# A change to a kernel

A Trainium2 kernel in raw Bass. Each change is traced through the code before it is run; then its result is given, and at the end why.

## The inputs

From the reference program:

~~~python
D_MODEL = 1024
BATCH = 1
SEQ = 1024
DEPTH = 1
DEC_BATCH = 8
DEC_SEQ = 4
PAST_LEN = 512
PAGE_SIZE = 128
MIX_WIDTH = D_MODEL
GDN_WIDTH = MIX_WIDTH // 2
GDN_HEADS = 4
GDN_DK = GDN_WIDTH // GDN_HEADS
GDN_DV = GDN_WIDTH // GDN_HEADS
GDN_CONV = 4
GDN_CHUNK = 64
DIFF_WIDTH = MIX_WIDTH - GDN_WIDTH
DIFF_HEADS = 4
DIFF_DV = DIFF_WIDTH // DIFF_HEADS
DIFF_DQK = DIFF_DV // 2
Q_BLOCK = 128
D_FF = 2816
FFN_CONV = 3
EPS = 1e-6
COL_GDN_Z = 3 * GDN_WIDTH
COL_GDN_B = 4 * GDN_WIDTH
COL_GDN_A = COL_GDN_B + GDN_HEADS
COL_DIFF = COL_GDN_A + GDN_HEADS
IN_COLS = COL_DIFF + 3 * DIFF_WIDTH
kernel_name = 'hybrid_gdn_diffattn_step'
~~~

The reference program's inputs, by name, type and shape:

~~~text
x_prompt: float32 [1, 1024, 1024]
x_sample: float32 [8, 4, 1024]
state_gdn_conv: float32 [1, 8, 3, 1536]
state_gdn_S: float32 [1, 8, 4, 128, 128]
cache_k: float32 [1, 40, 128, 4, 128]
cache_v: float32 [1, 40, 128, 4, 128]
page_table: int32 [8, 4]
state_ffn_conv: float32 [1, 8, 2, 5632]
attn_norm_g: float32 [1, 1024]
w_in: float32 [1, 1024, 3592]
gdn_conv_w: float32 [1, 4, 1536]
gdn_A_log: float32 [1, 4]
gdn_dt_bias: float32 [1, 4]
gdn_out_norm_g: float32 [1, 128]
diff_q_norm_g: float32 [1, 64]
diff_k_norm_g: float32 [1, 64]
diff_lambda_q1: float32 [1, 64]
diff_lambda_k1: float32 [1, 64]
diff_lambda_q2: float32 [1, 64]
diff_lambda_k2: float32 [1, 64]
diff_subln_g: float32 [1, 128]
w_out: float32 [1, 1024, 1024]
ffn_norm_g: float32 [1, 1024]
w_up: float32 [1, 1024, 5632]
ffn_conv_w: float32 [1, 3, 5632]
ffn_conv_b: float32 [1, 5632]
w_down: float32 [1, 2816, 1024]
~~~

## The kernel

This version passes the check below. Parts that the changes do not touch are left out, as marked.

~~~python
import math
from contextlib import ExitStack
import concourse.bass as bass
from concourse import mybir
F32 = mybir.dt.float32
F32R = mybir.dt.float32r
BF16 = mybir.dt.bfloat16
I32 = mybir.dt.int32
ALU = mybir.AluOpType
ACT = mybir.ActivationFunctionType
AX = mybir.AxisListType
P = 128
D = 1024
KT = D // P
SEQ = 1024
NB = 8
NL = 4
NS = NB * NL
T = SEQ + NS
NG = 3
TG = T // NG
H = 4
DH = 128
HALF = 64
GW = H * DH
CG = 4
CF = 3
# ... lines 28 to 31 left out
PAGE = 128
NPG = 4
# ... lines 34 to 38 left out
NT = SEQ // P
CREDIT = 2
G_PAD, F_PAD = CG - 1, CF - 1
# ... lines 42 to 47 left out
def done(n):
    return n + 1 + CREDIT
# ... lines 50 to 53 left out
def over(ap, axis, shape):
    return ap.unsqueeze(axis).to_broadcast(shape)
# ... lines 56 to 73 left out
def hybrid_step(nc, i, o):
    held = []
    def sem(name):
        held.append(nc.alloc_semaphore(name=name))
        return held[-1]
# ... lines 79 to 88 left out
    c = {
        "ident": keep.sb("ident", [P, P]),
        "ones": keep.sb("ones", [P, P]),
        "cols": keep.sb("cols", [P, 2 * KT]),
# ... lines 93 to 95 left out
        "pages": keep.sb("pages", [1, NB * NPG], I32),
        "gtail": keep.sb("gtail", [P, 3 * H, G_TAIL]),
        "gcol": keep.sb("gcol", [P, 3 * H, NB * G_PAD + CG]),
# ... lines 99 to 103 left out
    x_hi = x_split.sb("x_hi", [P, KT, T], F32R)
    x_lo = x_split.sb("x_lo", [P, KT, T], F32R)
# ... lines 106 to 108 left out
    phase(norm_and_projection, i, o, c, feat, ba, x_hi, x_lo, x_scratch, z_scratch, z_out)
# ... lines 110 to 118 left out
    o_at = o_split.take(4 * 2 * KT * T)
    o_hi = o_split.at("o_hi", [P, KT, T], F32R, o_at)
    o_lo = o_split.at("o_lo", [P, KT, T], F32R, o_at + 4 * KT * T)
    c["free"] = o_split.top
# ... lines 123 to 130 stand in the diff
    return mm
def norm_and_projection(nc, i, o, c, feat, ba, x_hi, x_lo, x_scratch, z_scratch, z_out, sem):
    m = Memory(nc, c["free"], c["buf_at"])
    raw = [m.sb(f"win_raw{s}", [P, KT, P]) for s in range(2)]
    w_hi = [m.sb(f"win_hi{s}", [P, KT, P], F32R) for s in range(2)]
    w_lo = [m.sb(f"win_lo{s}", [P, KT, P], F32R) for s in range(2)]
# ... lines 137 to 150 left out
    sq_hi, sq_lo = ([[m.at(f"head_sq_{x}{z}{s}", [P, TG], F32R, at + 4 * TG * (2 * s + (x == "lo"))) for s in range(2)]
                     for z, at in enumerate((c["feat_at"] + 4 * T * (3 * H + 2), buf_at))] for x in ("hi", "lo"))
    root = [m.at(f"head_root{s}", [P, TG], F32, scale_at + 4 * TG * (2 + s)) for s in range(2)]
    rows = m.at("rows", [20, P], F32, scale_at)
    lam = m.at("lam", [P, 4, HALF], F32, scale_at + 4 * P)
    diag = [m.at(f"x_diag{s}", [P, P], F32, scale_at + 4 * P * (3 + s)) for s in range(2)]
# ... lines 157 to 159 left out
    rstd = m.sb("x_rstd", [P, NT + 1])
    flat = feat.rearrange("p a t -> p (a t)")
    x_in = [flat[:, t * D:(t + 1) * D] for t in range(NT + 1)]
    value = [flat[:, (NT + 1 + s) * D:(NT + 2 + s) * D].rearrange("p (k t) -> p k t", k=KT) for s in range(2)]
    squares = flat[:, (NT + 3) * D:(NT + 4) * D]
    xT = feat[:, 3 * H:5 * H, :]
    lam_prod = buf[:, 0, 0:2 * HALF].rearrange("p (x d) -> p x d", x=2)
    state_rows = buf[0:NB * G_PAD + CG, 2:4, 0:3 * GW // 2]
    tail_tok = [flat[0:G_TAIL, 3 * H * T + a * GW:3 * H * T + (a + 1) * GW] for a in range(3)]
    ba_T = feat[0:4 * H, 3 * H + 3, :]
    psum = [m.ps(f"proj{s}", [P, NG, 512]) for s in range(2)]
    small = m.ps("proj_small", [P, 2, 512])
    K0, V0, Q0, Z0 = 3 * H, 4 * H, 5 * H, 6 * H
    NTILE = 7 * H
# ... lines 174 to 184 stand in the diff
    split_hi, split_lo = sem("win_split_hi"), sem("win_split_lo")
    projected, evacuated = sem("win_projected"), sem("win_evacuated")
    state_put, tail_kept = sem("g_state_put"), sem("g_tail_kept")
    tap0, taps, tap_step = sem("g_tap0"), sem("g_taps"), sem("g_tap_step")
    pads = sem("g_pads")
    ba_loaded, ba_split, ba_projected, ba_kept, ba_turned, ba_put = (
        sem(f"ba_{x}") for x in ("loaded", "split", "projected", "kept", "turned", "put"))
# ... lines 192 to 195 left out
    sq_made, sq_hi_made, sq_lo_made, sq_summed, sq_rooted, root_inverted, normed = (
        sem(f"h_{x}") for x in ("sq_made", "sq_hi_made", "sq_lo_made", "sq_summed", "sq_rooted", "root_inverted", "normed"))
    w = i["w_in"][0].rearrange("(k p) n -> p k n", p=P)
    def rows_of(t):
# ... lines 200 to 205 stand in the diff
        if n < Q0:
            return COL_DIFF + 2 * GW + (n - V0) * P
        if n < Z0:
            return COL_DIFF + (n - Q0) * P
# ... lines 210 to 247 left out
    def pairs(eng, first, last, body):
        with eng.Fori(first // 2, last // 2) as it:
# ... lines 250 to 256 left out
                         tok[p % NTOK][:, :]).then_inc(tok_out[p % NTOK], 16)
        else:
            sp.dma_start(o[x + "_sample"].rearrange("a b l h d -> (a b l) (h d)"), tok[p % NTOK][0:NS, :]
                         ).then_inc(tok_out[p % NTOK], 16)
# ... lines 261 to 282 stand in the diff
                    load(2 * it + s, s, it * (2 * P) + s * P)
            for n in range(K0, NTILE):
                load(n, n % 2, column(n))
                if K0 + 4 <= n < K0 + 7:
                    a = n - K0 - 4
                    sp.wait_ge(tail_rows, a + 1)
                    sp.dma_start(o["gdn_conv_prompt"][0, 0, :, a * GW:(a + 1) * GW], tail_tok[a][0:G_PAD, :]).then_inc(tail_out, 16)
                    sp.dma_start(o["gdn_conv_sample"][0].rearrange("b r w -> (b r) w")[:, a * GW:(a + 1) * GW],
                                 tail_tok[a][G_PAD:G_TAIL, :]).then_inc(tail_out, 16)
# ... lines 292 to 305 left out
        def _(pool):
            pool.sem_inc(state_put, CREDIT)
            pool.sem_inc(tail_kept, CREDIT)
            pool.memset(c["ident"][:, :], 0.0).then_inc(consts_zero, 1)
            pool.memset(c["ones"][:, :], 1.0).then_inc(consts_zero, 1)
            pool.memset(c["eps"][:, :], D * EPS).then_inc(consts_zero, 1)
            pool.memset(head_eps[:, 0:1], EPS).then_inc(eps_put, 1)
            pool.memset(head_eps[:, 1:2], HALF * EPS).then_inc(eps_put, 1)
            pool.wait_ge(consts_zero, 3)
            pool.affine_select(out=c["ident"][:, :], in_=c["ident"][:, :], compare_op=ALU.not_equal, fill=1.0, base=0,
                               pattern=[[-1, P]], channel_multiplier=1).then_inc(consts, 1)
            for t in range(NT + 1):
                pool.wait_ge(x_hi_done, t + 1)
                n = rows_of(t)
                nc.gpsimd.tensor_tensor(x_lo[:, :, tokens(t)], value[t % 2][:, :, 0:n], r32(x_hi[:, :, tokens(t)]),
                                        ALU.subtract).then_inc(x_lo_done, 1)
            pool.wait_ge(state_turned, 1)
            pool.wait_ge(lam_step, 2)
            for s in range(2):
                pool.memset(pre[s][:, 0:G_PAD], 0.0).then_inc(pads, 1)
            pool.wait_ge(cols_kept, 6)
            def body(n, s):
                pool.wait_ge(taps, done(n - 2))
                nc.gpsimd.tensor_copy(samples(pre[s], G_SAMPLE, G_PAD, 0, G_PAD),
                                      c["gcol"][:, bass.ds(n, 1), 0:NB * G_PAD].rearrange("p o (b r) -> p (o b) r", r=G_PAD)
                                      ).then_inc(state_put, 1)
                pool.wait_ge(evacuated, done(n))
                nc.gpsimd.tensor_copy(c["gtail"][:, bass.ds(n, 1), 0:G_PAD], pre[s][:, SEQ:SEQ + G_PAD].unsqueeze(1))
                nc.gpsimd.tensor_copy(c["gtail"][:, bass.ds(n, 1), G_PAD:G_TAIL].rearrange("p o (b r) -> p (o b) r", r=G_PAD),
                                      samples(pre[s], G_SAMPLE, G_PAD, NL, G_PAD)).then_inc(tail_kept, 1)
# ... lines 336 to 358 left out
                pool.wait_ge(sq_hi_made, j + 1)
                nc.gpsimd.tensor_tensor(lo[:, :], sq[j % 2][:, :], r32(hi[:, :]), ALU.subtract).then_inc(sq_lo_made, 1)
            for j in range(NJ):
# ... lines 362 to 385 stand in the diff
            nc.scalar.preload_act_table(ACT.Sqrt)
            act.wait_ge(consts_zero, 3)
            def root_of(t):
                n = rows_of(t)
                act.wait_ge(x_loaded[t], 16)
                nc.scalar.activation(squares[0:n, :], x_in[t][0:n, :], ACT.Square, accum_out=square_sum[0:n, t:t + 1]
                                     ).then_inc(squared, 1)
# ... lines 393 to 401 stand in the diff
                act.wait_ge(projected, done(n - 2))
# ... lines 403 to 416 stand in the diff
            nc.scalar.activation(ba_w[:, :, 0:2 * H], ba_raw[:, :, :], ACT.Copy).then_inc(ba_split, 1)
            act.wait_ge(lam_step, 2)
            nc.scalar.activation(lam_sum[:, 2:4], lam_sum[:, 0:2], ACT.Exp).then_inc(lam_exp, 1)
            nc.scalar.preload_act_table(ACT.Silu)
            def drain_gdn(n, s):
                act.wait_ge(taps, done(n - 2))
                act.wait_ge(tail_kept, done(n - 2))
                nc.scalar.copy(pre[s][:, G_PAD:G_PAD + 2 * TG].rearrange("p (g t) -> p g t", g=2), psum[s][:, 0:2, 0:TG])
                nc.scalar.copy(pre[s][:, G_PAD + 2 * TG:G_SAMPLE], psum[s][:, 2, 0:TG - NS])
                nc.scalar.copy(samples(pre[s], G_SAMPLE, G_PAD, G_PAD, NL),
                               psum[s][:, 2, TG - NS:TG].rearrange("p (b l) -> p b l", b=NB)).then_inc(evacuated, 1)
                act.wait_ge(evacuated, done(n))
                act.wait_ge(state_put, done(n))
                nc.scalar.activation(acc[s][:, 0:G_OUT], pre[s][:, 0:G_OUT], ACT.Copy,
                                     scale=c["gcol"][:, bass.ds(n, 1), NB * G_PAD:NB * G_PAD + 1].rearrange("p o r -> p (o r)")
# ... lines 432 to 434 left out
                nc.scalar.activation(feat[:, bass.ds(n, 1), SEQ:T].rearrange("p o (b l) -> p (o b) l", b=NB),
                                     samples(acc[s], G_SAMPLE, G_PAD, 0, NL), ACT.Silu)
            def gdn_tile(n, s):
                act.wait_ge(projected, done(n))
# ... lines 439 to 441 left out
            act.wait_ge(cols_kept, 6)
            pairs(act, 0, K0, gdn_tile)
            def keep_ba(g):
# ... lines 445 to 447 left out
                nc.scalar.copy(ba_T[:, g * TG:(g + 1) * TG], small[0:4 * H, g % 2, 0:TG]).then_inc(ba_kept, 1)
# ... lines 449 to 455 left out
            def keep_rows(p):
# ... lines 457 to 460 left out
                nc.scalar.copy(tok[p % NTOK][0:n, :], small[0:n, bank("rows", p), :]).then_inc(tok_kept, 1)
            def gate_functions():
# ... lines 463 to 468 left out
                nc.scalar.activation(a_neg[:, :, :], a_neg[:, :, :], ACT.Ln, bias=c["ones"][:, 0:1], scale=1.0).then_inc(gate_act, 1)
                nc.scalar.preload_act_table(ACT.Sqrt)
            for n in range(K0, NTILE):
# ... lines 472 to 475 left out
                act.wait_ge(projected, done(n))
                if n + 2 < NTILE:
                    high(n + 2, s)
                if n < V0 or Q0 <= n < Z0:
# ... lines 480 to 484 left out
                    nc.scalar.copy(feat[:, t, :].rearrange("p (g t) -> p g t", g=NG), psum[s][:, :, 0:TG]).then_inc(evacuated, 1)
                elif n < Q0:
# ... lines 487 to 489 left out
                    nc.scalar.copy(buf[:, n - V0, 0:T].rearrange("p (g t) -> p g t", g=NG), psum[s][:, :, 0:TG]).then_inc(evacuated, 1)
                else:
# ... lines 492 to 495 left out
                    nc.scalar.copy(acc[s][:, 0:T].rearrange("p (g t) -> p g t", g=NG), psum[s][:, :, 0:TG]).then_inc(evacuated, 1)
# ... lines 497 to 508 left out
        def _(dve):
            dve.sem_inc(split_lo, CREDIT)
            dve.sem_inc(taps, CREDIT)
            dve.sem_inc(tap_step, 2 * CREDIT)
            def low(n, s):
# ... lines 514 to 585 stand in the diff
                                               accum_out=lam_sum[:, j:j + 1]).then_inc(lam_step, 1)
            dve.wait_ge(lam_exp, 1)
            nc.vector.tensor_tensor(c["neglam"][:, :], lam_sum[:, 3:4], lam_sum[:, 2:3], ALU.subtract).then_inc(lam_step, 1)
            dve.wait_ge(lam_step, 3)
            nc.vector.tensor_scalar(c["neglam"][:, :], c["neglam"][:, :], LAM_INIT, None, ALU.subtract)
            def gdn_tile(n, s):
                low(n + 2, s)
                dve.wait_ge(tap0, done(n))
                for j in range(1, CG):
                    if j >= 2:
                        dve.wait_ge(tap_step, 2 * n + (2 * CREDIT + j - 1))
                    ins = nc.vector.scalar_tensor_tensor(
                        out=acc[s][:, 0:G_OUT], in0=pre[s][:, j:j + G_OUT],
                        scalar=c["gcol"][:, bass.ds(n, 1), NB * G_PAD + j:NB * G_PAD + j + 1].rearrange("p o r -> p (o r)"),
                        in1=acc[s][:, 0:G_OUT], op0=ALU.mult, op1=ALU.add)
                    ins.then_inc(tap_step if j < CG - 1 else taps, 1)
            pairs(dve, 0, K0, gdn_tile)
            def keep_gates():
                turned = small[:, 1, 0:(NT + 1) * 4 * H].rearrange("p (t x c) -> p t x c", x=2, c=2 * H)
# ... lines 605 to 610 left out
            def keep_tail(a):
# ... lines 612 to 614 left out
                nc.vector.tensor_copy(tail_tok[a], small[0:G_TAIL, a % 2, :]).then_inc(tail_rows, 1)
            def gate_arguments():
# ... lines 617 to 619 left out
                bias = over(dt_bias[:, :], 1, [P, NT, H])
# ... lines 621 to 626 left out
            def log_decays():
# ... lines 628 to 631 left out
                nc.vector.scalar_tensor_tensor(out=ba[:, :, H:2 * H], in0=a_pos[:, :, :], scalar=-1.0,
                                               in1=over(a_log[:, :], 1, [P, NT + 1, H]), op0=ALU.mult, op1=ALU.mult)
# ... lines 634 to 641 left out
            for n in range(K0, NTILE):
                if n + 2 < NTILE:
                    low(n + 2, n % 2)
                if n == K0:
                    nc.vector.tensor_copy(ones_r[:, :], c["ones"][:, :]).then_inc(ones_put, 1)
                    nc.vector.tensor_scalar(halves_r[:, :], c["ones"][:, :], 0.0, None, ALU.mult).then_inc(ones_put, 1)
                    dve.wait_ge(ones_put, 2)
                    for x in range(2):
                        half = slice(x * HALF, (x + 1) * HALF)
                        nc.vector.tensor_copy(halves_r[half, half], c["ones"][half, half]).then_inc(ones_put, 1)
# ... lines 652 to 658 left out
                    log_decays()
                for at in ((n, 2), (n + 1, 0), (n + 1, 1)):
                    for j in jobs_in(*at):
                        head_scale(j)
# ... lines 663 to 726 stand in the diff
                for g in range(NG):
                    mm = project_group(nc, psum[s][:, g, 0:TG], g, w_hi[s], w_lo[s], x_hi, x_lo)
                mm.then_inc(projected, 1)
            pairs(pe, 2, K0, tile)
            def gates(g):
# ... lines 732 to 735 left out
                for k in range(KT):
                    for x in (x_hi, x_lo):
                        mm = nc.tensor.matmul(small[0:4 * H, g % 2, 0:TG], ba_w[:, k, :], x[:, k, g * TG:(g + 1) * TG],
                                              start=(k == 0 and x is x_hi), stop=(k == KT - 1 and x is x_lo))
                mm.then_inc(ba_projected, 1)
            def turn_gates():
                pe.wait_ge(ba_kept, NG)
                for t in range(NT + 1):
                    n = rows_of(t)
                    mm = nc.tensor.transpose(small[0:n, 1, t * 4 * H:(t + 1) * 4 * H], ba_T[:, tokens(t)],
                                             c["ident"][0:4 * H, 0:4 * H])
                mm.then_inc(ba_turned, 1)
            def turn_tail(a):
# ... lines 749 to 754 left out
                for j in range(4):
                    mm = nc.tensor.transpose(small[0:G_TAIL, a % 2, j * P:(j + 1) * P], c["gtail"][:, 4 * a + j, :], c["ident"][:, :])
                mm.then_inc(tail_turned, 1)
            def sum_squares(j):
# ... lines 759 to 766 left out
                nc.tensor.matmul(small[:, bank("job", j), 0:TG], summed[:, :], lo[:, :], start=False, stop=True).then_inc(sq_summed, 1)
            def turn_rows(p):
# ... lines 769 to 775 left out
                for h in range(H):
                    src = buf[:, h, tokens(t)] if p <= NT else feat[:, 4 * H + h, tokens(t)]
                    mm = nc.tensor.transpose(small[0:n, bank("rows", p), h * P:(h + 1) * P], src, c["ident"][:, :])
                mm.then_inc(tok_turned, 1)
            for n in range(K0, NTILE):
                s = n % 2
                pe.wait_ge(split_lo, done(n))
                pe.wait_ge(evacuated, done(n - 2))
                for g in range(NG):
                    mm = project_group(nc, psum[s][:, g, 0:TG], g, w_hi[s], w_lo[s], x_hi, x_lo)
                    if g == NG - 1:
                        mm.then_inc(projected, 1)
# ... lines 788 to 844 left out
def delta_and_attention(nc, i, o, c, feat, ba, key_in, at_scratch, dd_scratch, z_out, sem):
    m = Memory(nc, c["free"], c["limit"])
    W4 = [P, H, P]
    NE = 2
# ... lines 849 to 858 left out
    M = m.sb("c_M", [P, H * HALF])
# ... lines 860 to 880 left out
    scored, maxed, expd, inverted, weighted, scaled, mapped = (
        sem(f"a_{n}") for n in ("scored", "maxed", "expd", "inverted", "weighted", "scaled", "mapped"))
# ... lines 883 to 903 left out
    group_end, count = [], 0
# ... lines 905 to 923 left out
    def diagonal(scratch):
        return bass.AP(tensor=scratch.tensor, offset=scratch.offset,
                       ap=[[SB16 * (P + 1), H * NBLK], [P, SB16], [1, SB16]])
# ... lines 927 to 936 left out
    def cols(h, b, at=0):
# ... lines 938 to 956 left out
    with nc.Block() as block:
        @block.sync
        def _(sp):
# ... lines 960 to 964 left out
            for n in range(NC):
# ... lines 966 to 968 left out
                sp.dma_start(blk[:, :, :], diagonal(at_scratch[n % 2])).then_inc(blk_in, 16)
# ... lines 970 to 978 left out
                for x in range(2):
                    sp.dma_start(diagonal(dd_scratch[n % 2, x]), blk_X[:, x, :, :]).then_inc(blk_out, 16)
# ... lines 981 to 997 left out
        def _(pool):
# ... lines 999 to 1008 left out
            def block_inverse(n):
# ... lines 1010 to 1018 left out
                for j in range(SB16 - 1):
# ... lines 1020 to 1023 left out
                    nc.gpsimd.tensor_tensor(t, over(blk[:, j, j + 1:SB16], 2, [H * NBLK, r, w]),
                                            over(blk_X[:, 0, j, 0:w], 1, [H * NBLK, r, w]), ALU.mult).then_inc(blk_step, 1)
# ... lines 1026 to 1083 left out
                    mm = nc.tensor.matmul(chain[0][:, h * P:(h + 1) * P], beta(n)[:, h:h + 1].to_broadcast([P, P]), c["ident"][:, :],
                                          start=True, stop=True)
# ... lines 1086 to 1103 left out
                    mm = nc.tensor.transpose(side[:, h * P:(h + 1) * P], feat[:, H + h, toks(n)], c["ident"][:, :])
# ... lines 1105 to 1112 left out
                    mm = nc.tensor.transpose(side[:, h * P:(h + 1) * P], feat[:, 2 * H + h, toks(n)], c["ident"][:, :])
# ... lines 1114 to 1225 left out
                    mm = nc.tensor.transpose(turned_ps[:, j, :], e[a % NE][0][:, b * P:(b + 1) * P], c["ident"][:, :])
# ... lines 1227 to 1290 left out
        def _(act):
# ... lines 1292 to 1303 left out
            def exps(a, x):
                n = (units[a][1] + 1) * P
                act.wait_ge(maxed, 2 * a + x + 1)
                nc.scalar.activation(e[a % NE][x][:, 0:n], score[x][:, 0:n], ACT.Exp, bias=nmax[:, a % NE, x:x + 1],
                                     scale=1.0, accum_out=total[:, a % NE, x:x + 1]).then_inc(expd, 1)
# ... lines 1309 to 1320 left out
            def keep_M(n, level):
                act.wait_ge(M_done, NLV * n + level + 1)
                if level == 0:
                    ins = nc.scalar.copy(M[:, 0:H * 16], chain[0][:, 0:H * 16])
                else:
                    for rows in blocks_of(level):
                        kept = slice(0, H * (16 << level))
                        ins = nc.scalar.copy(M[second_half(rows), kept], chain[0][second_half(rows), kept])
                ins.then_inc(M_kept, 1)
# ... lines 1330 to 1369 left out
        def _(dve):
            def arguments(n):
# ... lines 1372 to 1377 left out
                for h in range(H):
                    ins = nc.vector.scalar_tensor_tensor(out=ET[:, h, :], in0=chain[0][:, h * P:(h + 1) * P], scalar=gcum[:, h:h + 1],
                                                         in1=far[:, :], op0=ALU.subtract, op1=ALU.add)
                ins.then_inc(arg_ready, 1)
# ... lines 1382 to 1396 left out
            def keys_by_token(n):
                dve.wait_ge(kt_done, n + 1)
                dve.wait_ge(beg_ready, n + 1)
                nc.vector.tensor_tensor(kbg[n % 2][:, :, :], heads(side[:, :]), over(beg[:, :], 2, W4), ALU.mult).then_inc(kbg_ready, 1)
                nc.vector.tensor_tensor(kdec[n % 2][:, :, :], heads(side[:, :]), ET[:, :, P - 1:P].to_broadcast(W4), ALU.mult
                                        ).then_inc(kdec_ready, 1)
            def values_by_token(n):
                dve.wait_ge(vt_done, n + 1)
                nc.vector.tensor_tensor(vb[n % 2][:, :, :], heads(side[:, :]), over(beta(n), 2, W4), ALU.mult).then_inc(vb_ready, 1)
            def extended(n, level):
                b = 16 << level
                dve.wait_ge(D_done, NLV * n + level + 1)
                for rows in lower_blocks(level):
                    at = rows if level == 0 else second_half(rows)
                    d = D(n)[at, :, first_half(rows)]
                    ins = nc.vector.tensor_tensor(d, d, heads(chain[1][at, 0:H * b]), ALU.subtract)
                if level < NLV - 1:
                    ins.then_inc(D_kept, 1)
                for rows in blocks_of(level):
                    d = DT(n)[first_half(rows), :, second_half(rows)]
                    ins = nc.vector.tensor_tensor(d, d, heads(chain[1][first_half(rows), H * HALF:H * HALF + H * b]), ALU.subtract)
                ins.then_inc(DT_kept, 1)
# ... lines 1419 to 1442 left out
            def difference(a):
# ... lines 1444 to 1446 left out
                nc.vector.reciprocal(inv[:, s, :], total[:, s, :]).then_inc(inverted, 1)
                dve.wait_ge(inverted, a + 1)
                nc.vector.tensor_scalar(e[s][0][:, 0:n], e[s][0][:, 0:n], inv[:, s, 0:1], None, ALU.mult).then_inc(scaled, 1)
                nc.vector.tensor_tensor(w2[:, s, 0:1], inv[:, s, 1:2], c["neglam"][:, :], ALU.mult).then_inc(weighted, 1)
                dve.wait_ge(scaled, a + 1)
# ... lines 1452 to 1491 left out
def sample_stage(nc, i, o, c, feat, ba, key_in, z_scratch, sem):
# ... lines 1493 to 1512 left out
    SB = NB // NBT
    RW = 2 * NL
    NR = H * RW
# ... lines 1516 to 1558 left out
    PE = {n: k + 1 for k, n in enumerate("first kv_turned A AA DT w vn qS o S0 S1 S2 S3 S4 S5 S6 S7 o_turned".split())}
# ... lines 1560 to 1567 left out
    scored, fresh_scored, masked, max_parts, maxed, expd, summed, inverse, weight, weighted, map_turned, map_kept, multiplied, out_kept, out_turned, out_added = (
        sem("p_" + n) for n in ("scored fresh_scored masked max_parts maxed expd summed inverse weight weighted map_turned "
# ... lines 1570 to 1572 left out
    squared, sq_summed, totalled, rooted, inverted, hi_done, lo_done, spread_done, normed, gated = (
        sem(f"o_{x}") for x in ("squared", "sq_summed", "totalled", "rooted", "inverted", "hi_done", "lo_done", "spread", "normed", "gated"))
    few_squared, few_summed, few_rooted, few_inverted, few_normed = (
        sem(f"o_few_{x}") for x in ("squared", "summed", "rooted", "inverted", "normed"))
# ... lines 1577 to 1585 left out
    def value(b, j):
# ... lines 1587 to 1600 left out
        h, half = head_and_half(x)
# ... lines 1602 to 1607 left out
    with nc.Block() as block:
# ... lines 1609 to 1628 left out
        def _(pool):
# ... lines 1630 to 1648 left out
            nc.gpsimd.tensor_tensor(row_g[:, :, :], over(up[:, :], 1, R), over(g_gate, 2, R), ALU.mult).then_inc(rows_ready, 1)
            nc.gpsimd.tensor_tensor(row_b[:, :, :], over(c["ident"][0:NS, 0:NS], 1, R), over(b_gate, 2, R), ALU.mult
                                    ).then_inc(rows_ready, 1)
# ... lines 1652 to 1659 left out
            for t in range(NBT):
                for x in range(2):
                    lo = x * HALF
                    dst = q_pad[t][lo:lo + HALF, :].rearrange("p (h s r) -> p h s r", h=H, s=SB)[:, :, :, x * NL:(x + 1) * NL]
                    src = feat[lo:lo + HALF, 3 * H:4 * H, SEQ + t * SB * NL:SEQ + (t + 1) * SB * NL]
                    ins = nc.gpsimd.tensor_copy(dst, src.rearrange("p h (s l) -> p h s l", s=SB))
                ins.then_inc(q_put, 1)
# ... lines 1667 to 1682 left out
            nc.gpsimd.tensor_copy(rows[:, :, 1, :], over(c["neglam"][0:1, 0:1], 2, [1, P // RW, NL])).then_inc(made, 1)
# ... lines 1684 to 1687 left out
            def load_values(b):
                for j in range(NPG):
                    src = load_page(pool, i, c, "cache_v", b, j)
                    if b < 4:
                        dst = feat[j:PAGE:NPG, H + 2 * b:H + 2 * b + 2, 0:SEQ]
                        pool.dma_start(dst, src.rearrange("p (a d) w -> p a (d w)", a=2)).then_inc(v_in[b], 16)
                    else:
                        pool.dma_start(val_wide[b - 4][j:PAGE:NPG, :, :], src).then_inc(v_in[b], 16)
# ... lines 1696 to 1699 left out
            for h in range(H):
                old = state[:, :, :].rearrange("p (b h) v -> p b h v", h=H)[:, :, h, :]
                last = e_row[:, h, :].rearrange("p (b l) -> p b l", b=NB)[:, :, NL - 1:NL]
# ... lines 1703 to 1713 left out
        def _(pe):
            def delta_first():
                pe.wait_ge(rows_ready, 2)
                ones = c["ones"][0:NS, :]
                for h in range(H):
                    nc.tensor.matmul(first_cols(AT_GB, 1)[mine(h), :], up[:, :], g_gate[:, h:h + 1], start=True, stop=True)
                    nc.tensor.matmul(first_cols(AT_GB + 1, 1)[mine(h), :], c["ident"][0:NS, 0:NS], b_gate[:, h:h + 1], start=True, stop=True)
# ... lines 1721 to 1732 left out
                        mm = nc.tensor.matmul(bank_b[mine(h), x * DH:(x + 1) * DH], rows[:, h, :], c["ident"][:, :], start=True, stop=True)
# ... lines 1734 to 1737 left out
                    mm = nc.tensor.matmul(bank_a[mine(h), 0:NS], AT[mine(h), :], c["ident"][mine(h), mine(h)], start=True, stop=True)
# ... lines 1739 to 1786 left out
                nc.tensor.transpose(bank_b[:, 0:P], o_rows[:, :], c["ident"][:, :]).then_inc(pe_done, 1)
            def sum_few(t):
                pe.wait_ge(few_squared, t + 1)
                nc.tensor.matmul(key_ps[t][:, 0:H * SB * NL], c["ones"][:, :], sq_few[t], start=True, stop=True).then_inc(few_summed, 1)
# ... lines 1791 to 1793 left out
                    nc.tensor.transpose(fresh_ps[1][:, t * NS:(t + 1) * NS], maskT[:, t, :], c["ident"][0:NS, 0:NS])
                nc.tensor.matmul(fresh_ps[0][:, 0:1], sign_row[:, :], c["ones"][0:1, 0:1], start=True, stop=True).then_inc(setup_ps, 1)
# ... lines 1796 to 1834 left out
                    nc.tensor.transpose(score[t][:, j * P:(j + 1) * P], e[t][:, j * PAGE:(j + 1) * PAGE], c["ident"][:, :])
                nc.tensor.transpose(fresh_ps[t][0:NS, 0:P], e[t][:, PAST:PAST + NS], c["ident"][:, :]).then_inc(map_turned, 1)
# ... lines 1837 to 1850 left out
                    mm = nc.tensor.transpose(fresh_ps[t][:, h * P:(h + 1) * P], out_rows[t][:, h * DH:(h + 1) * DH], c["ident"][:, :])
# ... lines 1852 to 2019 left out
        def _(dve):
# ... lines 2021 to 2030 left out
                nc.vector.tensor_reduce(out=fold[:, :], in_=c["ident"][:, :].rearrange("p (h t) -> p t h", h=H), axis=AX.X, op=ALU.add
                                        ).then_inc(dve_done, 1)
# ... lines 2033 to 2125 left out
            def add_rows(t):
                dve.wait_ge(out_turned, t + 1)
                for h in range(H):
                    own_rows = fresh_ps[t][:, h * P:(h + 1) * P].rearrange("p (s a x l) -> p s a l x", s=SB, x=2, l=NL)[:, :, h]
                    dst = feat[:, 3 * H + h, SEQ + t * SB * NL:SEQ + (t + 1) * SB * NL].rearrange("p (s l) -> p s l", l=NL)
# ... lines 2131 to 2134 left out
            def low(g):
                n = width(g)
                dve.wait_ge(hi_done, g + 1)
                nc.vector.tensor_tensor(roots_lo[g % 2][:, 0:n], roots[:, 0:n], r32(roots_hi[g % 2][:, 0:n]), ALU.subtract
                                        ).then_inc(lo_done, 1)
# ... lines 2140 to 2151 left out
                nc.vector.tensor_copy(spread_r[:, x * SET:(x + 1) * SET, :], over(c["ident"][:, x:P:NS], 2, [P, SET, P])
                                      ).then_inc(spread_made, 1)
# ... lines 2154 to 2203 left out
def output_and_mlp(nc, i, o, c, feat, o_hi, o_lo, o_at, feat_at, x_scratch, sem):
# ... lines 2205 to 2207 left out
    raw = [m.sb(f"w_raw{s}", [P, KT, P]) for s in range(2)]
    w_hi = [m.sb(f"w_hi{s}", [P, KT, P], F32R) for s in range(2)]
    w_lo = [m.sb(f"w_lo{s}", [P, KT, P], F32R) for s in range(2)]
# ... lines 2211 to 2213 left out
    rstd = m.sb("h_rstd", [P, T])
    rows = m.sb("f_rows", [NRW, Q * P])
    x_hi = m.at("h_hi", [P, KT, T], F32R, feat_at + 4 * 3 * H * T)
    low_at = [feat_at + 4 * k * T for k in range(4)] + [m.take(4 * T) for k in range(4)]
    x_lo = [m.at(f"h_lo{k}", [P, T], F32R, low_at[k]) for k in range(KT)]
# ... lines 2219 to 2236 left out
    loaded = [sem(f"w_loaded{s}") for s in range(2)]
    split_hi, split_lo = sem("w_split_hi"), sem("w_split_lo")
    unit_done, unit_kept = sem("unit_done"), sem("unit_kept")
    x_in, o_hi_done, o_lo_done = sem("x_in"), sem("w_o_hi_done"), sem("w_o_lo_done")
    squared, gathered, h_hi_done, h_lo_done = (sem(f"hn_{x}") for x in ("squared", "gathered", "hi_done", "lo_done"))
    totalled, rooted, inverted = (sem(f"hn_{x}") for x in ("totalled", "rooted", "inverted"))
    rows_in, rows_turned, rows_kept = sem("f_rows_in"), sem("f_rows_turned"), sem("f_rows_kept")
# ... lines 2244 to 2246 left out
    d_loaded, d_split_hi, d_split_lo, partial, summed = (sem(f"dn_{x}") for x in ("loaded", "split_hi", "split_lo", "partial", "summed"))
# ... lines 2248 to 2261 left out
    with nc.Block() as block:
# ... lines 2263 to 2334 left out
        def _(act):
# ... lines 2336 to 2363 left out
            def first_tap(it, k):
# ... lines 2365 to 2370 left out
                nc.scalar.activation(
                    acc[s][:, 0:F_OUT], pre[s][:, 0:F_OUT], ACT.Identity,
                    scale=col[:, bass.ds(j, 1), NB * F_PAD:NB * F_PAD + 1].rearrange("p o r -> p (o r)"),
# ... lines 2374 to 2420 left out
        def _(dve):
# ... lines 2422 to 2425 left out
            def low(n, s):
                dve.wait_ge(split_hi, done(n))
                nc.vector.tensor_tensor(w_lo[s][:, :, :], raw[s][:, :, :], r32(w_hi[s][:, :, :]), ALU.subtract).then_inc(split_lo, 1)
# ... lines 2429 to 2445 left out
                nc.vector.scalar_tensor_tensor(out=x_lo[n][:, :], in0=hT[:, n, :], scalar=c["cols"][:, KT + n:KT + n + 1],
                                               in1=r32(x_hi[:, n, :]), op0=ALU.mult, op1=ALU.subtract).then_inc(h_lo_done, 1)
# ... lines 2448 to 2573 left out
                    mm = nc.tensor.transpose(down[q][:, j * NRW:(j + 1) * NRW], rows[:, j * P:(j + 1) * P], c["ident"][0:NRW, 0:NRW])
# ... lines 2575 to 2601 left out
                        mm = nc.tensor.matmul(down[g][:, 0:TG], c["ones"][:, :], rstd[:, g * TG:(g + 1) * TG], start=True, stop=True)
# ... lines 2603 to 2648 left out
                    mm = nc.tensor.transpose(up[2 + q % 2][0:F_TAIL, j * P:(j + 1) * P], tail[:, 4 * q + j, :], c["ident"][:, :])
# ... lines 2650 to 2658 left out
                        mm = nc.tensor.transpose(up[2 + half][:, (n % 4) * P:(n % 4 + 1) * P], hT[:, t, n * P:(n + 1) * P], c["ident"][:, :])
# ... lines 2660 to 2683 left out
                    mm = nc.tensor.transpose(up[2 + half][0:NS, (t % 4) * P:(t % 4 + 1) * P], hT[:, t, SEQ:T], c["ident"][:, :])
# ... lines 2685 to 2694 left out
def kernel(**inputs):
# ... lines 2696 to 2700 left out
    arrays, ins, outs = {}, {}, {}
    for name in _INS:
        a = _np.ascontiguousarray(inputs[name])
        arrays[f"in_{name}"] = a
        ins[name] = nc.dram_tensor(f"in_{name}", a.shape, _mybir.dt.from_np(a.dtype), kind="ExternalInput").ap()
    for name, shape in _OUTS:
        outs[name] = nc.dram_tensor(f"out_{name}", shape, F32, kind="ExternalOutput").ap()
# ... lines 2708 to 2710 left out
~~~

## The check

Each version is built for the chip and then run in the instruction-level simulator with its race detector on. The run must end, and the outputs must be finite and agree with the reference within bounds. A version can fail by a data race, a semaphore race, a deadlock, NaN or inf, wrong values, a read of memory that it has not written, or a refusal by the build. The simulator fills memory that was never written with NaN and refuses most reads of bytes that still belong to an earlier tile. The race detector takes semaphore waits and drains, with what follows from them, as order. Queue order serves between TensorE's matmuls and transposes, except in the row-tile case below; on another engine it does not order a compute instruction's write after an earlier compute instruction's read, whatever the distance. It also counts as data races, when nothing orders them, two engines on one PSUM bank and 32-partition quadrant, reads included; two matmuls from different row tiles of one tiling mode into one bank and quadrant; and two Pool instructions in which different Q7 cores both read or both write the same 16 partitions, the cores being counted from each operand's start partition. A wait on an engine's compute instruction covers its earlier compute instructions. Most reads of SBUF or PSUM bytes last written under another tensor's name are refused, padding included.

## Change 1, to the kernel above

~~~diff
--- before.py
+++ after.py
@@ -123,8 +123,8 @@
     phase(output_and_mlp, i, o, c, feat, o_hi, o_lo, o_at, feat_at, x_scratch)
 def ln_rows(ap):
     return ap.rearrange("a (k p) -> (a k) p", p=P)
-def project_group(nc, out, g, w_hi, w_lo, x_hi, x_lo):
-    for k in range(KT):
+def project_group(nc, out, g, w_hi, w_lo, x_hi, x_lo, ks=range(KT)):
+    for k in ks:
         for i, (w, x) in enumerate(((w_hi, x_hi), (w_hi, x_lo), (w_lo, x_hi))):
             mm = nc.tensor.matmul(out, w[:, k, :], x[:, k, g * TG:(g + 1) * TG],
                                   start=(k == 0 and i == 0), stop=(k == KT - 1 and i == 2))
@@ -174,11 +174,11 @@
     NJ = 4 * H * NG
     NPIECE = 2 * (NT + 1)
     NR = NB * G_PAD + CG
-    params_in, x_loaded = sem("params_in"), [sem(f"x_loaded{t}") for t in range(NT + 1)]
+    rows_in, params_in, x_loaded = sem("rows_in"), sem("params_in"), [sem(f"x_loaded{t}") for t in range(NT + 1)]
     consts_zero, consts = sem("consts_zero"), sem("consts")
     rows_turned, state_turned, cols_kept = sem("rows_turned"), sem("state_turned"), sem("cols_kept")
     squared, rooted, inverted, diag_made = (sem(f"x_{n}") for n in ("squared", "rooted", "inverted", "diag_made"))
-    scaled, valued, x_hi_done, x_lo_done = (sem(f"x_{n}") for n in ("scaled", "valued", "hi_done", "lo_done"))
+    broadcast, valued, x_hi_done, x_lo_done = (sem(f"x_{n}") for n in ("broadcast", "valued", "hi_done", "lo_done"))
     raw_turned, raw_kept, scratch_out = sem("x_raw_turned"), sem("x_raw_kept"), sem("x_scratch_out")
     lam_step, lam_exp = sem("lam_step"), sem("lam_exp")
     loaded = [sem(f"win_loaded{s}") for s in range(2)]
@@ -200,6 +200,8 @@
         return P if t < NT else NS
     def tokens(t):
         return slice(t * P, t * P + rows_of(t))
+    def raw_bank(t, half):
+        return psum[half][:, 2 - t % 2, :]
     def column(n):
         if n < V0:
             return COL_DIFF + GW + (n - K0) * P
@@ -261,22 +263,38 @@
     with nc.Block() as block:
         @block.sync
         def _(sp):
+            def parameters(count, pairs_of):
+                for dst, src in pairs_of:
+                    sp.dma_start(dst, src).then_inc(count, 16)
             for t in range(NT):
                 sp.dma_start(x_in[t], i["x_prompt"][0, t * P:(t + 1) * P, :]).then_inc(x_loaded[t], 16)
+                if t == 0:
+                    parameters(rows_in, ((rows[0:KT, :], ln_rows(i["attn_norm_g"])), (rows[KT:2 * KT, :], ln_rows(i["ffn_norm_g"]))))
+                if t == 1:
+                    parameters(rows_in, (
+                        (rows[16:17, :], i["gdn_out_norm_g"]), (rows[17:18, :], i["diff_subln_g"]),
+                        (rows[18:19, 0:HALF], i["diff_q_norm_g"]), (rows[18:19, HALF:P], i["diff_q_norm_g"]),
+                        (rows[19:20, 0:HALF], i["diff_k_norm_g"]), (rows[19:20, HALF:P], i["diff_k_norm_g"])))
                 if t == 3:
                     sp.dma_start(raw[0][:, :, :], w[:, :, 0:P]).then_inc(loaded[0], 16)
+                    parameters(params_in, (
+                        (state_rows[0:NB * G_PAD, :, :], i["state_gdn_conv"].rearrange("a b r (x w) -> (a b r) x w", x=2)),
+                        (state_rows[NB * G_PAD:NR, :, :], i["gdn_conv_w"].rearrange("a r (x w) -> (a r) x w", x=2))))
                 if t == 5:
                     sp.dma_start(raw[1][:, :, :], w[:, :, P:2 * P]).then_inc(loaded[1], 16)
             sp.dma_start(x_in[NT][0:NS, :], i["x_sample"].rearrange("b l d -> (b l) d")).then_inc(x_loaded[NT], 16)
             sp.dma_start(ba_raw[:, :, :], w[:, :, COL_BA:COL_DIFF]).then_inc(ba_loaded, 16)
             sp.dma_start(dt_bias[:, :], i["gdn_dt_bias"].to_broadcast([P, H])).then_inc(rate_in, 16)
             sp.dma_start(a_log[:, :], i["gdn_A_log"].to_broadcast([P, H])).then_inc(rate_in, 16)
+            for x, name in enumerate(("diff_lambda_q1", "diff_lambda_k1", "diff_lambda_q2", "diff_lambda_k2")):
+                sp.dma_start(lam[:, x, :], i[name].to_broadcast([P, HALF])).then_inc(params_in, 16)
+            sp.dma_start(c["pages"][:, :], i["page_table"].rearrange("(o b) n -> o (b n)", o=1)).then_inc(params_in, 16)
             def load(n, s, col):
                 sp.wait_ge(split_lo, done(n - 2))
                 sp.dma_start(raw[s][:, :, :], w[:, :, bass.ds(col, P)]).then_inc(loaded[s], 16)
             for s in range(2):
                 load(2 + s, s, (2 + s) * P)
-            sp.wait_ge(raw_kept, NT + 1)
+            sp.wait_ge(raw_kept, 2 * (NT + 1))
             sp.dma_start(x_scratch, xT).then_inc(scratch_out, 16)
             with sp.Fori(2, K0 // 2) as it:
                 for s in range(2):
@@ -362,24 +380,6 @@
                 square(j)
         @block.scalar
         def _(act):
-            for dst, src in (
-                (rows[0:KT, :], ln_rows(i["attn_norm_g"])),
-                (rows[KT:2 * KT, :], ln_rows(i["ffn_norm_g"])),
-                (rows[16:17, :], i["gdn_out_norm_g"]),
-                (rows[17:18, :], i["diff_subln_g"]),
-                (rows[18:19, 0:HALF], i["diff_q_norm_g"]),
-                (rows[18:19, HALF:P], i["diff_q_norm_g"]),
-                (rows[19:20, 0:HALF], i["diff_k_norm_g"]),
-                (rows[19:20, HALF:P], i["diff_k_norm_g"]),
-                (state_rows[0:NB * G_PAD, :, :], i["state_gdn_conv"].rearrange("a b r (x w) -> (a b r) x w", x=2)),
-                (state_rows[NB * G_PAD:NR, :, :], i["gdn_conv_w"].rearrange("a r (x w) -> (a r) x w", x=2)),
-                (lam[:, 0, :], i["diff_lambda_q1"].to_broadcast([P, HALF])),
-                (lam[:, 1, :], i["diff_lambda_k1"].to_broadcast([P, HALF])),
-                (lam[:, 2, :], i["diff_lambda_q2"].to_broadcast([P, HALF])),
-                (lam[:, 3, :], i["diff_lambda_k2"].to_broadcast([P, HALF])),
-                (c["pages"][:, :], i["page_table"].rearrange("(o b) n -> o (b n)", o=1)),
-            ):
-                nc.scalar.dma_start(dst, src).then_inc(params_in, 16)
             act.sem_inc(split_hi, CREDIT)
             act.sem_inc(evacuated, CREDIT)
             act.sem_inc(tap0, CREDIT)
@@ -393,9 +393,16 @@
                 act.wait_ge(squared, t + 1)
                 nc.scalar.activation(rms[0:n, t:t + 1], square_sum[0:n, t:t + 1], ACT.Sqrt, bias=c["eps"][0:n, 0:1], scale=1.0
                                      ).then_inc(rooted, 1)
+            def diagonal(t):
+                n = rows_of(t)
+                act.wait_ge(inverted, t + 1)
+                if t >= 2:
+                    act.wait_ge(broadcast, t - 1)
+                nc.scalar.activation(diag[t % 2][0:n, 0:n], c["ident"][0:n, 0:n], ACT.Copy, scale=rstd[0:n, t:t + 1]
+                                     ).then_inc(diag_made, 1)
             def x_high(t):
                 n = rows_of(t)
-                act.wait_ge(valued, 2 * t + 2)
+                act.wait_ge(valued, t + 1)
                 nc.scalar.copy(x_hi[:, :, tokens(t)], value[t % 2][:, :, 0:n]).then_inc(x_hi_done, 1)
             def high(n, s):
                 act.wait_ge(loaded[s], high_loaded(n, s))
@@ -403,14 +410,20 @@
                 nc.scalar.activation(w_hi[s][:, :, :], raw[s][:, :, :], ACT.Copy).then_inc(split_hi, 1)
             def high_loaded(n, s):
                 return 8 * (n - s) + 16
-            for t in range(NT + 1):
+            def first_high(n):
+                act.wait_ge(loaded[n], 16)
+                nc.scalar.activation(w_hi[n][:, :, :], raw[n][:, :, :], ACT.Copy).then_inc(split_hi, 1)
+            root_of(0)
+            act.wait_ge(consts, 1)
+            diagonal(0)
+            root_of(1)
+            for t in range(2, NT + 1):
                 root_of(t)
-                if t >= 2:
-                    x_high(t - 2)
-                if t in (5, 6):
-                    nc_high = t - 5
-                    act.wait_ge(loaded[nc_high], 16)
-                    nc.scalar.activation(w_hi[nc_high][:, :, :], raw[nc_high][:, :, :], ACT.Copy).then_inc(split_hi, 1)
+                diagonal(t - 1)
+                x_high(t - 2)
+                if t in (3, 4):
+                    first_high(t - 3)
+            diagonal(NT)
             x_high(NT - 1)
             x_high(NT)
             act.wait_ge(ba_loaded, 16)
@@ -514,72 +527,47 @@
                 dve.wait_ge(split_hi, done(n))
                 nc.vector.tensor_tensor(w_lo[s][:, :, :], raw[s][:, :, :], r32(w_hi[s][:, :, :]),
                                         ALU.subtract).then_inc(split_lo, 1)
-            def diagonal(t):
+            def inverse(t):
                 n = rows_of(t)
                 dve.wait_ge(rooted, t + 1)
                 nc.vector.reciprocal(rstd[0:n, t:t + 1], rms[0:n, t:t + 1]).then_inc(inverted, 1)
-                dve.wait_ge(inverted, t + 1)
-                if t >= 2:
-                    dve.wait_ge(scaled, 2 * t - 2)
-                nc.vector.tensor_scalar(diag[t % 2][0:n, 0:n], c["ident"][0:n, 0:n], rstd[0:n, t:t + 1], None, ALU.mult
-                                        ).then_inc(diag_made, 1)
             def values(t):
                 n = rows_of(t)
+                dve.wait_ge(raw_kept, 2 * t + 2)
                 if t >= 2:
                     dve.wait_ge(x_lo_done, t - 1)
-                for half in range(2):
-                    ks = slice(half * 4, half * 4 + 4)
-                    dve.wait_ge(scaled, 2 * t + half + 1)
-                    nc.vector.tensor_tensor(value[t % 2][:, ks, 0:n], small[:, half, :].rearrange("p (k t) -> p k t", k=4)[:, :, 0:n],
-                                            over(c["cols"][:, ks], 2, [P, 4, n]), ALU.mult).then_inc(valued, 1)
+                dve.wait_ge(broadcast, t + 1)
+                for k in range(KT):
+                    ins = nc.vector.scalar_tensor_tensor(out=value[t % 2][:, k, 0:n], in0=xT[:, k, tokens(t)], scalar=c["cols"][:, k:k + 1],
+                                                         in1=small[:, t % 2, 0:n], op0=ALU.mult, op1=ALU.mult)
+                ins.then_inc(valued, 1)
             def keep_raw(t):
                 n = rows_of(t)
                 for half in range(2):
                     dve.wait_ge(raw_turned, 2 * t + half + 1)
-                    ins = nc.vector.tensor_copy(xT[:, half * 4:half * 4 + 4, tokens(t)],
-                                                psum[half][:, 2, :].rearrange("p (k t) -> p k t", k=4)[:, :, 0:n])
-                ins.then_inc(raw_kept, 1)
-            dve.wait_ge(consts, 1)
-            diagonal(0)
-            diagonal(1)
+                    nc.vector.tensor_copy(xT[:, half * 4:half * 4 + 4, tokens(t)],
+                                          raw_bank(t, half).rearrange("p (k t) -> p k t", k=4)[:, :, 0:n]).then_inc(raw_kept, 1)
+            keep_raw(0)
+            inverse(0)
             dve.wait_ge(rows_turned, 1)
             nc.vector.tensor_scalar(c["cols"][:, :], psum[0][:, 0, 0:2 * KT], D ** 0.5, None, ALU.mult).then_inc(cols_kept, 1)
             for j, scale in enumerate((DH ** 0.5, (1.0 - LAM_INIT) * DH ** 0.5, 1.0, HALF ** 0.5)):
                 nc.vector.tensor_scalar(c["gain"][:, j:j + 1], psum[0][:, 0, 2 * KT + j:2 * KT + j + 1], scale, None,
                                         ALU.mult).then_inc(cols_kept, 1)
             dve.wait_ge(cols_kept, 1)
-            values(0)
-            diagonal(2)
-            values(1)
-            diagonal(3)
-            dve.wait_ge(state_turned, 1)
-            nc.vector.tensor_copy(c["gcol"][:, :, :].rearrange("p a b -> p (a b)"), psum[1][:, 0, 0:3 * H * NR]).then_inc(cols_kept, 1)
-            values(2)
-            diagonal(4)
-            keep_raw(0)
-            values(3)
-            diagonal(5)
-            keep_raw(1)
-            values(4)
-            low(0, 0)
-            diagonal(6)
-            keep_raw(2)
-            values(5)
-            low(1, 1)
-            diagonal(7)
-            keep_raw(3)
-            values(6)
-            diagonal(8)
-            keep_raw(4)
-            values(7)
-            keep_raw(5)
-            values(8)
-            for t in range(6, NT + 1):
+            for t in range(1, NT + 1):
+                inverse(t)
                 keep_raw(t)
+                values(t - 1)
+                if t == 2:
+                    dve.wait_ge(state_turned, 1)
+                    nc.vector.tensor_copy(c["gcol"][:, :, :].rearrange("p a b -> p (a b)"), psum[1][:, 0, 0:3 * H * NR]).then_inc(cols_kept, 1)
+                if t in (3, 4):
+                    low(t - 3, t - 3)
+            values(NT)
             dve.wait_ge(ba_split, 1)
             nc.vector.tensor_tensor(ba_w[:, :, 2 * H:4 * H], ba_raw[:, :, :], r32(ba_w[:, :, 0:2 * H]), ALU.subtract).then_inc(ba_split, 1)
-            dve.wait_ge(params_in, 16 * 15)
-            dve.wait_ge(state_turned, 1)
+            dve.wait_ge(params_in, 16 * 7)
             for j in range(2):
                 nc.vector.tensor_tensor_reduce(out=lam_prod[:, j, :], in0=lam[:, 2 * j, :], in1=lam[:, 2 * j + 1, :], scale=1.0,
                                                scalar=0.0, op0=ALU.mult, op1=ALU.add,
@@ -663,64 +651,63 @@
         @block.tensor
         def _(pe):
             pe.sem_inc(projected, CREDIT)
-            def scale_turn(t):
+            def raw_turn(t):
+                n = rows_of(t)
+                pe.wait_ge(x_loaded[t], 16)
+                for half in range(2):
+                    if t >= 2:
+                        pe.wait_ge(raw_kept, 2 * t + half - 3)
+                    for j in range(4):
+                        k = 4 * half + j
+                        mm = nc.tensor.transpose(raw_bank(t, half)[:, j * P:j * P + n], x_in[t][0:n, k * P:(k + 1) * P],
+                                                 c["ident"][0:n, 0:n])
+                    mm.then_inc(raw_turned, 1)
+            def broadcast_root(t):
                 n = rows_of(t)
                 pe.wait_ge(diag_made, t + 1)
-                for half in range(2):
-                    if t >= 1:
-                        pe.wait_ge(valued, 2 * t + half - 1)
-                    for j in range(4):
-                        k = 4 * half + j
-                        mm = nc.tensor.matmul(small[:, half, j * P:j * P + n], x_in[t][0:n, k * P:(k + 1) * P], diag[t % 2][0:n, 0:n],
-                                              start=True, stop=True)
-                    mm.then_inc(scaled, 1)
-            def raw_turn(t):
-                n = rows_of(t)
-                if t >= 1:
-                    pe.wait_ge(raw_kept, t)
-                for half in range(2):
-                    for j in range(4):
-                        k = 4 * half + j
-                        mm = nc.tensor.transpose(psum[half][:, 2, j * P:j * P + n], x_in[t][0:n, k * P:(k + 1) * P],
-                                                 c["ident"][0:n, 0:n])
-                    mm.then_inc(raw_turned, 1)
-            def first_tiles(n, g, last_token_tile):
-                pe.wait_ge(split_lo, done(n))
-                pe.wait_ge(x_lo_done, last_token_tile + 1)
-                return project_group(nc, psum[n][:, g, 0:TG], g, w_hi[n], w_lo[n], x_hi, x_lo)
+                if t >= 2:
+                    pe.wait_ge(valued, t - 1)
+                nc.tensor.matmul(small[:, t % 2, 0:n], c["ones"][0:n, :], diag[t % 2][0:n, 0:n], start=True, stop=True
+                                 ).then_inc(broadcast, 1)
+            def first_tiles(n, g, last_token_tile, ks=range(KT)):
+                if ks.start == 0:
+                    pe.wait_ge(split_lo, done(n))
+                    pe.wait_ge(x_lo_done, last_token_tile + 1)
+                return project_group(nc, psum[n][:, g, 0:TG], g, w_hi[n], w_lo[n], x_hi, x_lo, ks)
             pe.wait_ge(consts, 1)
-            pe.wait_ge(params_in, 16 * 15)
+            raw_turn(0)
+            pe.wait_ge(rows_in, 16 * 8)
             nc.tensor.transpose(psum[0][:, 0, 0:20], rows[:, :], c["ident"][0:20, 0:20]).then_inc(rows_turned, 1)
-            scale_turn(0)
+            raw_turn(1)
+            broadcast_root(0)
+            raw_turn(2)
+            broadcast_root(1)
+            pe.wait_ge(params_in, 16 * 2)
             for j in range(3 * H):
                 half, at = j // (3 * H // 2), j % (3 * H // 2)
                 mm = nc.tensor.transpose(psum[1][:, 0, j * NR:(j + 1) * NR], state_rows[:, half, at * P:(at + 1) * P],
                                          c["ident"][0:NR, 0:NR])
             mm.then_inc(state_turned, 1)
-            scale_turn(1)
-            scale_turn(2)
-            raw_turn(0)
-            scale_turn(3)
-            raw_turn(1)
-            scale_turn(4)
+            raw_turn(3)
+            broadcast_root(2)
+            raw_turn(4)
+            broadcast_root(3)
+            raw_turn(5)
+            broadcast_root(4)
             pe.wait_ge(cols_kept, 6)
-            first_tiles(0, 0, 2)
-            raw_turn(2)
-            scale_turn(5)
-            first_tiles(1, 0, 2)
-            raw_turn(3)
-            scale_turn(6)
-            raw_turn(4)
-            scale_turn(7)
-            first_tiles(0, 1, 5)
-            raw_turn(5)
-            scale_turn(8)
-            first_tiles(1, 1, 5)
-            for t in range(6, NT + 1):
-                raw_turn(t)
-            pe.wait_ge(raw_kept, NT + 1)
-            first_tiles(0, 2, NT).then_inc(projected, 1)
-            first_tiles(1, 2, NT).then_inc(projected, 1)
+            for t in range(5, NT):
+                x = t - 5
+                first_tiles(x // 2, 0, 2, range(x % 2 * KT // 2, (x % 2 + 1) * KT // 2))
+                raw_turn(t + 1)
+                broadcast_root(t)
+            first_tiles(1, 0, 2, range(KT // 2, KT))
+            broadcast_root(NT)
+            pe.wait_ge(raw_kept, 2 * (NT + 1))
+            for g, last in ((1, 5), (2, NT)):
+                for n in range(2):
+                    mm = first_tiles(n, g, last)
+                    if g == 2:
+                        mm.then_inc(projected, 1)
             def tile(n, s):
                 pe.wait_ge(split_lo, done(n))
                 pe.wait_ge(evacuated, done(n - 2))
~~~

### Trace

1. The hunks in order.
 - `project_group` gains `ks`; the start and stop flags still test k against 0 and KT-1.
 - Semaphores: `rows_in` is new, and `scaled` becomes `broadcast`.
 - `raw_bank(t, half)` is `psum[half][:, 2 - t % 2, :]`: bank 2 for even t, bank 1 for odd t.
 - SP takes over the 15 parameter DMAs. Eight go on `rows_in` and seven on `params_in`. The `raw_kept` wait becomes 18.
 - ACT loses those DMAs and gains `diagonal`, `first_high` and a new loop. `x_high` waits for `valued` t+1.
 - DVE gets `inverse`, `values` reading `xT` and `small`, and `keep_raw` with one increment per half.
 - PE gets `raw_turn` on two banks, `broadcast_root` and split `first_tiles`.

2. Raw banks. `raw_turn(t)` waits `raw_kept >= 2 * t + half - 3`. At t=2 this is 1 and 2, which are `keep_raw(0)` halves 0 and 1, the last readers of bank 2. At t=3 it is 3 and 4 (tile 1, bank 1). At t=8 it is 13 and 14 (tile 6, bank 2). Bank 0 of `psum[0]` holds the turned rows and bank 0 of `psum[1]` the turned state; neither is a raw bank. `first_tiles` with g=0 writes bank 0 after `cols_kept` 6, which covers both evacuations. With g=1 and 2 it comes after `raw_kept` 18. No bank meets two engines.

3. `small` and `diag`. `broadcast_root(t)` writes bank t%2 after `valued >= t - 1`, that is after `values(t-2)`, its last reader. At t=8 the wait is 7, which is `values(6)`. `diagonal(t)` rewrites `diag[t % 2]` after `broadcast >= t - 1`, that is after the matmul of t-2. The matmul gives ones.T times a diagonal, so every partition holds rstd along the tokens; the sample tile uses 32 rows and 32 columns. `c["ones"]` is covered because Pool raises `consts` after `consts_zero` 3.

4. `values(t)`. Is each operand written and legal? `in0` is `xT`, in SBUF, covered by `raw_kept >= 2 * t + 2` on the same engine. The scalar is `c["cols"]`, covered by `cols_kept` 1. `in1` is in PSUM, the only PSUM tensor input, which the Trainium skill's PSUM page allows. `value[t % 2]` is reused after `x_lo_done >= t - 1`; Pool got there through `x_hi_done`, so ACT's read of tile t-2 is covered too. Columns of `feat`: `x_in` ends at 9216, `value` at 11264, `squares` at 12288, and `xT` starts at 12·1056 = 12672. No overlap.

5. Does the new interleaving lock?
 - DVE: `keep_raw(0)`, `inverse(0)`, the rows, then inverse(1), keep_raw(1), values(0). This needs `broadcast` 1. PE reaches it after raw_turn(0), the rows and raw_turn(1). ACT made diagonal(0) after `inverted` 1.
 - At DVE t=2, values(1) needs broadcast 2. PE's raw_turn(2) needs keep_raw(0), and diagonal(1) comes after root_of(2). PE then turns the state, and DVE's `state_turned` wait follows.
 - At t=3, ACT runs diagonal(2), x_high(1), first_high(0). values(2) needs broadcast 3, whose matmul needs valued 1 and diag_made 3. low(0) needs `split_hi` 3, which is CREDIT 2 plus first_high(0).
 - PE's first `first_tiles` needs `split_lo` 3 and `x_lo_done` 3, from x_high(2) at ACT t=4, which depends on values(2). None of these waits on that tile.
 - At PE t=7, x=2: `split_lo` 4 comes from low(1) at DVE t=4. Last, broadcast_root(8) needs valued 7 and diagonal(8), both reachable.
 No cycle.

6. Split groups. `x % 2 * KT // 2` gives 0 or 4. The trips t=5,6,7 run (tile 0, k 0-3), (tile 0, k 4-7), (tile 1, k 0-3), and then (tile 1, k 4-7). Start falls at k=0 and stop at k=7. Matmuls in between write other banks, so the zero region of the open group is not touched. The sum survives.

7. `rows_in`. The DMAs are 2 at t=0 and 6 at t=1, and PE waits `16 * 8`, the whole total. All rows 0-19 are written by then. That wait can only be met in one way.

8. `params_in`. SP at t=3 issues two DMAs into `state_rows`. After the x loads, ba, dt_bias and a_log it issues four `lam` DMAs and the page table: `sp.dma_start(lam[:, x, :], ...).then_inc(params_in, 16)` and one more. Total 7·16 = 112. DVE's `dve.wait_ge(params_in, 16 * 7)` takes the full count and is sound.

9. PE, however, has `pe.wait_ge(params_in, 16 * 2)` and then transposes `state_rows`. Can the 32 come from anything but the two state DMAs? Between the state DMAs and the `lam` DMAs SP issues only DMAs: the first `sp.wait_ge` among the printed lines is in `load`, after all seven. So all seven may be in flight together. The Trainium skill's DMA page says completion is not FIFO per issuing engine, and that a wait on a semaphore shared by in-flight DMAs can pass on the increments of a later one before an earlier one has landed. It also says HWDGE posts 16−k at once, so a DMA on few engines raises the count early. The page-table DMA lands on one partition; depending on how its row is split it may give such early counts.

10. Does anything else order PE behind the state DMAs? PE's earlier waits are `consts`, `x_loaded[0..2]`, `rows_in` 128, `raw_kept` and `diag_made`. `x_loaded[3]` would not cover the state DMAs either, its DMA being issued before them. `state_turned` comes after the read. Before the change PE waited `16 * 15`, the entire total, so the question did not arise. Here the wait for 32 can be met by `lam` and page increments: a semaphore race, with a stale `state_rows` read behind it.

11. Remaining places. `loaded[n]` is 16 from a single DMA per slot until `load(2 + s)`, which waits `split_lo`. `high_loaded(2, 0)` = 32 is the total issued by then. The dropped `state_turned` wait before `lam_prod` is harmless: `lam_prod` is in `buf[:, 0]`, the state in `buf[:, 2:4]`, and DVE already waited at t=2. The x scratch store waits for all 18 raw copies.

12. Weighing. Banks, slots, order of engines and arithmetic close. The partial wait on `params_in` does not: seven unordered DMAs raise one semaphore and PE proceeds at 32 of 112. The ambiguity is in the program on every schedule, while a really stale read of `state_rows` happens only on some. The forecast is a semaphore race at `pe.wait_ge(params_in, 16 * 2)`.

Verdict before the run: it fails with a semaphore race (chance of passing: 10 in 100).

### Result

The version failed with a semaphore race.

~~~text
SemaphoreRace: PE (I-1771) waits for semaphore $103 params_in >= 32, which can be met by SP (I-117) (incremented it to 16), SP (I-118) (incremented it to 32) and also by SP (I-129) (incremented it to 64), SP (I-130) (incremented it to 80): on hardware the wait may pass after either.
~~~

## Trying a fix

Step 9 found it: PE (I-1771) waits params_in >= 32, meant for SP (I-117) and (I-118), but SP (I-129) and (I-130) raise the same unordered count. The state rows need their own semaphore; the remaining total becomes 16 * 5.

~~~diff
--- before.py
+++ after.py
@@ -176,4 +176,5 @@
     NR = NB * G_PAD + CG
     rows_in, params_in, x_loaded = sem("rows_in"), sem("params_in"), [sem(f"x_loaded{t}") for t in range(NT + 1)]
+    conv_rows_in = sem("conv_rows_in")
     consts_zero, consts = sem("consts_zero"), sem("consts")
     rows_turned, state_turned, cols_kept = sem("rows_turned"), sem("state_turned"), sem("cols_kept")
@@ -278,5 +279,5 @@
                 if t == 3:
                     sp.dma_start(raw[0][:, :, :], w[:, :, 0:P]).then_inc(loaded[0], 16)
-                    parameters(params_in, (
+                    parameters(conv_rows_in, (
                         (state_rows[0:NB * G_PAD, :, :], i["state_gdn_conv"].rearrange("a b r (x w) -> (a b r) x w", x=2)),
                         (state_rows[NB * G_PAD:NR, :, :], i["gdn_conv_w"].rearrange("a r (x w) -> (a r) x w", x=2))))
@@ -568,5 +569,5 @@
             dve.wait_ge(ba_split, 1)
             nc.vector.tensor_tensor(ba_w[:, :, 2 * H:4 * H], ba_raw[:, :, :], r32(ba_w[:, :, 0:2 * H]), ALU.subtract).then_inc(ba_split, 1)
-            dve.wait_ge(params_in, 16 * 7)
+            dve.wait_ge(params_in, 16 * 5)
             for j in range(2):
                 nc.vector.tensor_tensor_reduce(out=lam_prod[:, j, :], in0=lam[:, 2 * j, :], in1=lam[:, 2 * j + 1, :], scale=1.0,
@@ -683,5 +684,5 @@
             raw_turn(2)
             broadcast_root(1)
-            pe.wait_ge(params_in, 16 * 2)
+            pe.wait_ge(conv_rows_in, 16 * 2)
             for j in range(3 * H):
                 half, at = j // (3 * H // 2), j % (3 * H // 2)
~~~

The two state DMAs alone raise conv_rows_in to 32, so PE's wait takes its whole total. The four lam DMAs and the page table raise params_in to 80, which DVE awaits in full. One more semaphore is needed, and a wait on params_in in a left-out line would be missed, though neither is likely to fail. The bank and slot waits recounted in steps 2 and 3 hold, so a second fault hidden behind this one is the main risk. Chance of passing: 86 in 100.

The patched version passed the check.

The pass confirms that waits on each semaphore's whole total, 32 on `conv_rows_in` and 80 on `params_in`, satisfy the race detector; the patched version was not run on a chip. The patch cures the fault, adds no wait and gives up no part of the change, only one more semaphore. The forecast's left-out wait on `params_in` was a guess; the pass shows none left above 80. No other printed place needs mending.

## Why change 1 failed

The message reports a wait that increments other than the intended ones can meet. For a wait for at least a count, an increment that it did not count is safe when it is ordered after the wait, or after the increments that the wait counted. The `lam` DMAs are ordered after neither: SP issues them with no wait behind the two state DMAs, and the Trainium skill's DMA page says that completion is not FIFO per issuing engine. Before the change all 15 parameter DMAs shared `params_in`, and PE waited `16 * 15`, so no increment was left uncounted.

A run on a chip could give wrong values: PE could transpose `state_rows` before it has landed, and DVE would then copy the stale values from PSUM into `c["gcol"]` (not run).

The trace in hindsight. The forecast was right by the right cause; steps 9 and 10 decided it. Recounted: `rows_in` is 2 + 6 = 8 DMAs, matching `16 * 8`; `raw_kept` ends at 2·9 = 18; `xT` starts at 12·1056 = 12672, above 12288. The patched version keeps the bank, split-group and interleaving changes of steps 2 to 6, so its pass settles those doubts for the simulator only. The trace named no second fault, and the run showed none.

To carry over. When a change lowers a wait from the full total of a DMA semaphore to a partial count, and nothing the waiting engine has already waited for shows that count reached, check that every increment left uncounted is ordered after the wait, or after the increments that the wait counts. If in that case one is ordered after neither, give the awaited group its own semaphore, wait for the full total, or add the missing order.
